# A change to a kernel

A Trainium2 kernel in Tile for eight cores. Each change is traced through the code before it is run; then its result is given, and at the end why.

## The inputs

From the reference program:

~~~python
D_MODEL = 1024
BATCH = 1
SEQ = 256
DEPTH = 1
CHUNK = 64
Q_BLOCK = 128
EPS = 1e-6
N_HEADS = 16
N_KV_HEADS = 4
HEAD_DIM = 64
ROPE_DIM = HEAD_DIM // 4
ROPE_THETA = 500000.0
IDX_HEADS = 8
IDX_DIM = 64
TOPK_MAX = 256
SSD_D_INNER = 2 * D_MODEL
SSD_HEAD_DIM = 64
SSD_HEADS = SSD_D_INNER // SSD_HEAD_DIM
SSD_GROUPS = 4
SSD_STATE = 128
SSD_CONV = 4
SSD_XBC = SSD_D_INNER + 2 * SSD_GROUPS * SSD_STATE
N_EXPERT_GROUPS = 4
EXPERTS_PER_GROUP = 8
EXPERT_TOPK = 2
EXPERT_HIDDEN = 256
Q_W = N_HEADS * HEAD_DIM
KV_W = N_KV_HEADS * HEAD_DIM
IQ_W = IDX_HEADS * IDX_DIM
SPLITS = (Q_W, KV_W, KV_W, IQ_W, IDX_DIM, IDX_HEADS, SSD_D_INNER, SSD_XBC, SSD_HEADS, D_MODEL, D_MODEL)
IN_PROJ_W = sum(SPLITS)
kernel_name = "hybrid_dsa_ssd_hiermoe_block"
~~~

The reference program's inputs, by name, type and shape, before any split over the cores:

~~~text
x: bfloat16 [1, 256, 1024]
attn_norm: bfloat16 [1, 1024]
w_in: bfloat16 [1, 1024, 9320]
q_norm: bfloat16 [1, 64]
k_norm: bfloat16 [1, 64]
idx_k_norm: bfloat16 [1, 64]
conv_w: bfloat16 [1, 4, 3072]
conv_b: bfloat16 [1, 3072]
dt_bias: bfloat16 [1, 32]
a_log: bfloat16 [1, 32]
d_skip: bfloat16 [1, 32]
ssd_norm: bfloat16 [1, 2048]
w_attn_branch: bfloat16 [1, 1024, 1024]
w_ssd_branch: bfloat16 [1, 2048, 1024]
w_out: bfloat16 [1, 1024, 1024]
ffn_norm: bfloat16 [1, 1024]
w_route_group: bfloat16 [1, 1024, 4]
b_route_group: bfloat16 [1, 4]
w_route_expert: bfloat16 [1, 1024, 32]
b_route_expert: bfloat16 [1, 32]
w_gate: bfloat16 [1, 4, 8, 1024, 256]
w_up: bfloat16 [1, 4, 8, 1024, 256]
w_down: bfloat16 [1, 4, 8, 256, 1024]
~~~

## The kernel

This version passes the check below. Parts that the changes do not touch are left out, as marked.

~~~python
import numpy as np
import concourse.bass as bass
from concourse import mybir
from concourse.kernels.custom_comms import mesh
F32 = mybir.dt.float32
BF = mybir.dt.bfloat16
ACT = mybir.ActivationFunctionType
ALU = mybir.AluOpType
AX = mybir.AxisListType
G = [list(range(8))]
C8 = ("core_a", "core_b", "hbm")
NEG = -1.0e30
EPS = 1e-6
CAP = 80
def input_shard_spec():
    return {
        "w_attn_branch": (None, C8, None),
        "w_ssd_branch": (None, C8, None),
        "w_gate": (None, ("core_a", "core_b"), "hbm", None, None),
        "w_up": (None, ("core_a", "core_b"), "hbm", None, None),
        "w_down": (None, ("core_a", "core_b"), "hbm", None, None),
    }
def _tables():
# ... lines 24 to 50 left out
    slt = np.zeros((128, 64))
# ... lines 52 to 63 left out
    cs4 = np.stack([np.tile(cos_[:, own], (1, 1, 4)) for cos_ in (cos2, sin2)], 2)
# ... lines 65 to 71 left out
    return tab, adm8, cs4.reshape(128, 4096).astype(np.float32), tabb, pair.astype(np.float32), np.tile(np.arange(1, 257), (128, 1))
def kernel(tc, ins, outs):
    nc = tc.nc
    V, S, P, T, Q = nc.vector, nc.scalar, nc.gpsimd, nc.tensor, nc.sync
# ... lines 76 to 90 left out
    with tc.sbuf_pool(name="sb", bufs=1) as sb, tc.sbuf_pool(name="sp_", bufs=12) as sp_, tc.sbuf_pool(name="lp_", bufs=4) as lp_, tc.psum_pool(name="pp", bufs=8) as pp:
        def st(name, shape, dt=F32, tag=None):
            return sb.tile(shape, dt, name=name, tag=tag or name)
        def tm(name, shape, dt=F32):
            n = int(np.prod(shape[1:])) * (4 if dt == F32 else 2)
            assert n <= 2048
            return (lp_ if n > 1024 else sp_).tile(shape, dt, name=name, tag="x")
        def ps(name, dt=F32):
            return pp.tile([128, 512 if dt == F32 else 1024], dt, name=name, tag="b")
        S.preload_act_table_set("natural_log_exp_and_others")
        xt = st("xt", [128, 2, 1024], BF, tag="xt")
# ... lines 102 to 106 left out
        S.dma_start(out=gAb[:], in_=ins["attn_norm"][0].rearrange("(k p) -> p k", p=128))
        S.dma_start(out=tabb[:, 0:128], in_=tabb_d[:, 0:128])
        wi = ins["w_in"][0].rearrange("(k p) n -> p k n", p=128)
        def wload(name, off, n, tag=None):
            w = st(name, [128, 8, n], BF, tag=tag)
            Q.dma_start(out=w[:], in_=wi[:, :, bass.ds(off, n)])
            return w
        gB1 = st("gB1", [128, 3, 64], BF)
        S.dma_start(out=gB1[:, 0, :], in_=ins["idx_k_norm"][:, :].to_broadcast([128, 64]))
        wA = st("wA", [128, 8, 848], BF, tag="wA")
        w_i = wA
        Q.dma_start(out=wA[:, :, 512:584], in_=wi[:, :, 2048:2120])
        Q.dma_start(out=wA[:, :, 584:588], in_=wi[:, :, bass.ds(pid * 4 + 7240, 4)])
        Q.dma_start(out=wA[:, :, 0:512], in_=wi[:, :, 1536:2048])
        tab = st("tab", [128, tab_np.shape[1]])
        Q.dma_start(out=tab[:], in_=tab_d[:, :])
        w_B = wload("w_B", grp * 128 + 6216, 128)
        w_C = wload("w_C", grp * 128 + 6728, 128)
        Q.dma_start(out=wA[:, :, 588:716], in_=wi[:, :, bass.ds(pid * 128, 128)])
        Q.dma_start(out=wA[:, :, 716:780], in_=wi[:, :, bass.ds(grp * 64 + 1024, 64)])
        Q.dma_start(out=wA[:, :, 780:844], in_=wi[:, :, bass.ds(grp * 64 + 1280, 64)])
# ... lines 128 to 145 left out
        Q.dma_start(out=vec[0:8, :], in_=ins["ffn_norm"][0].rearrange("(k p) -> k p", p=128))
        Q.dma_start(out=gB1[:, 1, :], in_=ins["q_norm"][:, :].to_broadcast([128, 64]))
        Q.dma_start(out=gB1[:, 2, :], in_=ins["k_norm"][:, :].to_broadcast([128, 64]))
        w_x = wload("w_x", pid * 256 + 4168, 256)
        Q.dma_start(out=tabb[:, 128:960], in_=tabb_d[:, 128:960])
        w_z = wload("w_z", pid * 256 + 2120, 256)
        w_g = st("w_g", [128, 8, 2, 128], BF)
        Q.dma_start(out=w_g[:, :, 0, :], in_=wi[:, :, bass.ds(pid * 128 + 7272, 128)])
        Q.dma_start(out=w_g[:, :, 1, :], in_=wi[:, :, bass.ds(pid * 128 + 8296, 128)])
        wa = st("wa", [128, 1024], BF)
        Q.dma_start(out=wa[:], in_=ins["w_attn_branch"][0])
        ws = st("ws", [128, 2, 1024], BF)
        Q.dma_start(out=ws[:], in_=ins["w_ssd_branch"][0].rearrange("(i p) n -> p i n", p=128))
        pair = st("pair", [128, 128])
        Q.dma_start(out=pair[:], in_=pair_d[:, :])
        iob = st("iob", [128, 256], BF)
        Q.dma_start(out=iob[:], in_=iota_d[:, :])
# ... lines 163 to 175 left out
        def loads0():
            V.memset(wgu[:, :, :, 0, 0:1], 0.0)
            V.memset(wdA[:, 0:2, 0, 0:1], 0.0)
            Q.dma_start(out=rb[:, 0:4], in_=ins["b_route_group"][:, :].to_broadcast([32, 4]))
            Q.dma_start(out=rb[:, 4:36], in_=ins["b_route_expert"][:, :].to_broadcast([32, 32]))
            Q.dma_start(out=wrb[:, :, 0:4], in_=ins["w_route_group"][0].rearrange("(k p) n -> p k n", p=128))
            Q.dma_start(out=wrb[:, :, 4:36], in_=ins["w_route_expert"][0].rearrange("(k p) n -> p k n", p=128))
            for e in range(4):
                for w, nm in ((wg[e], "w_gate"), (wu[e], "w_up")):
                    Q.dma_start(out=w, in_=ins[nm][0, 0, e].rearrange("(k p) n -> p k n", p=128))
            load_d(0)
            load_d(1)
        def load_d(e):
            Q.dma_start(out=wd[e], in_=ins["w_down"][0, 0, e].rearrange("(k p) n -> p k n", p=128))
        def loads1():
            P.memset(wdA[:, 2:4, 0, 0:1], 0.0)
            load_d(2)
            load_d(3)
        def last_trigger():
            return next(i for i in reversed(nc.cur_bb.bb.instructions) if "RemoteDMABroadcast" in type(i).__name__)
        o = 0
        def tb(n):
            nonlocal o
            a = tab[:, o:o + n]; o += n
            return a
        ident, perm, c16, s16, u0, sel, mske, msko = [tb(n) for n in (128, 128, 32, 32, 256, 32, 8, 8)]
        tri = u0[:, 0:128]
        identb, neg2 = tabb[:, 0:128], tabb[:, 128:384]
        sel3 = tabb[0:96, 384:896]
        slt = tabb[:, 896:960]
# ... lines 206 to 213 left out
        def rpow(o_, i_, shape_ap):
            P.tensor_tensor(o_, i_, shape_ap, ALU.pow)
        ET = mybir.EngineType
        def projT(name, lhs):
            p_ = ps(name)
            for k in range(8):
                for hl in range(2):
                    T.matmul(p_[:, 0:256], lhsT=lhs(k), rhs=xhl[:, k, hl, :], start=(k == 0 and hl == 0), stop=(k == 7 and hl == 1))
            return p_
        def projN(p_, t, n, w):
            for k in range(8):
                for hl in range(2):
                    T.matmul(p_[:, 0:n], lhsT=xhl[:, k, hl, t * 128:(t + 1) * 128], rhs=w(k), start=(k == 0 and hl == 0), stop=(k == 7 and hl == 1))
        gA = st("gA", [128, 8])
        xhl = st("xhl", [128, 8, 2, 256], BF)
        xohl = st("xohl", [128, 8, 2, 32], BF)
        ss = st("ss", [128, 2])
        junk = st("junk", [128, 1024], BF)
        es = st("es", [128, 2])
        ms = st("ms", [128, 2])
        rstd = st("rstd", [128, 2])
        RS = st("RS", [128, 256])
        cc = c16.rearrange("p (t d) -> p t d", t=2)
        sn = s16.rearrange("p (t d) -> p t d", t=2)
        with tc.manual_schedule(engines={ET.PE, ET.Activation, ET.DVE}):
            V.tensor_copy(gA[:], gAb[:])
            for k2 in range(4):
                tp = ps("tp", BF)
                for kk in range(2):
                    for t in range(2):
                        k = 2 * k2 + kk
                        T.transpose(tp[:, kk * 256 + t * 128:kk * 256 + (t + 1) * 128], xt[:, t, k * 128:(k + 1) * 128], identb)
                for kk in range(2):
                    k = 2 * k2 + kk
                    S.activation(xhl[:, k, 0, :], tp[:, kk * 256:(kk + 1) * 256], ACT.Copy, scale=gA[:, k:k + 1])
                for kk in range(2):
                    k = 2 * k2 + kk
# ... lines 251 to 258 left out
            for t in range(2):
                S.activation(junk[:], xt[:, t, :], ACT.Square, accum_out=ss[:, t:t + 1])
                S.activation(A1[:, t, :], pi[t][:, 0:76], ACT.Copy)
            V.tensor_scalar(ms[:], ss[:], 1.0 / 1024, EPS, op0=ALU.mult, op1=ALU.add)
            V.tensor_scalar(es[:], ms[:], EPS, None, op0=ALU.mult)
            S.activation(rstd[:], ms[:], ACT.Ln)
            S.activation(rstd[:], rstd[:], ACT.Exp, scale=-0.5)
            iqp = ps("iqp")
            for j in range(4):
                for k in range(8):
                    for hl in range(2):
                        T.matmul(iqp[:, j * 32:(j + 1) * 32], lhsT=w_i[:, k, j * 128:(j + 1) * 128], rhs=xohl[:, k, hl, :], start=(k == 0 and hl == 0), stop=(k == 7 and hl == 1))
            iqs = st("iqs", [128, 128])
            iwp = ps("iwp")
# ... lines 273 to 278 left out
            V.reduce_sum(hs1[:], sq1_[:], axis=AX.X)
            V.scalar_tensor_tensor(hs1[:], hs1[:], 1.0 / 64, es[:], op0=ALU.mult, op1=ALU.add)
            S.activation(hs1[:], hs1[:], ACT.Ln)
            S.activation(hs1[:], hs1[:], ACT.Exp, scale=-0.5)
            S.activation(iqs[:], iqp[:, 0:128], ACT.Copy)
            gBi = st("gBi", [128, 64])
            V.tensor_copy(gBi[:], gB1[:, 0, :])
# ... lines 286 to 290 left out
            for j in range(2):
                V.tensor_tensor(r2_[:, :, j * 8:j * 8 + 8], A1[:, :, 8 - j * 8:16 - j * 8], sn[:, :, j * 8:j * 8 + 8], ALU.mult)
            V.tensor_tensor(A1[:, :, 0:16], r1_[:], r2_[:], ALU.add)
            iqpp = ps("iqpp")
            T.matmul(iqpp[:, 0:128], lhsT=perm, rhs=iqs[:], start=True, stop=True)
# ... lines 296 to 304 left out
            iqT = st("iqT", [128, 128])
            V.tensor_tensor(iqT[:], iqt1[:], iqt2[:], ALU.add)
            S.activation(RS[:], rsp[:, 0:256], ACT.Copy)
            pB = projT("xp", lambda k: w_B[:, k, :])
            ikT = st("ikT", [128, 256])
            tq = ps("tq")
            for t in range(2):
                for b in range(2):
                    T.matmul(tq[b * 64:(b + 1) * 64, t * 128:(t + 1) * 128], lhsT=A1[:, t, 0:64], rhs=ident, start=True, stop=True)
            S.activation(ikT[:], tq[:, 0:256], ACT.Copy)
            vp2 = ps("vp2", BF)
            for i in range(4):
                T.transpose(vp2[:, 16 * i:16 * i + 5], rw[:, i * 128:(i + 1) * 128], identb[0:5, 0:5])
            vvc = st("vvc", [128, 4, 5])
            iws = st("iws", [128, 2])
            iwj = st("iwj", [128, 8])
            wdg = st("wdg", [128, 2, 32])
            for a, mk in enumerate((mske, msko)):
                V.scalar_tensor_tensor(iwj[:], iwp[:, 0:8], 1.0, mk, op0=ALU.mult, op1=ALU.mult, accum_out=iws[:, a:a + 1])
            for a in range(2):
                V.tensor_scalar(wdg[:, a, :], sel, iws[:, a:a + 1], None, op0=ALU.mult)
            rel = st("rel", [128, 2, 256], tag="rel")
            for a in range(2):
                sp = ps("sp")
                T.matmul(sp[:, 0:256], lhsT=iqT[a * 64:(a + 1) * 64, :], rhs=ikT[a * 64:(a + 1) * 64, :], start=True, stop=True)
                S.activation(rel[:, a, :], sp[:, 0:256], ACT.Relu)
            V.tensor_copy(vvc[:], vp2[:, 0:64].rearrange("p (i j) -> p i j", i=4)[:, :, 0:5])
            xc = st("xc", [128, 4, 260], tag="xc")
            P.memset(xc[:, :, 0:3], 0.0)
            sc = st("sc", [128, 4, 256], tag="xt")
            acc = {}
            def cv0(i, p_):
                if p_ is None:
                    V.tensor_tensor(xc[:, i, 3:259], xc[:, i, 3:259], RS[:], ALU.mult)
                else:
                    V.tensor_tensor(xc[:, i, 3:259], p_[:, 0:256], RS[:], ALU.mult)
                acc[i] = tm(f"acc{i}", [128, 256])
                S.activation(acc[i][:], xc[:, i, 0:256], ACT.Identity, scale=vvc[:, i, 0:1], bias=vvc[:, i, 4:5])
            def cvj(i, j):
                V.scalar_tensor_tensor(acc[i][:], xc[:, i, j:j + 256], vvc[:, i, j:j + 1], acc[i][:], op0=ALU.mult, op1=ALU.add)
            def cvt(i):
                th = tm(f"th{i}", [128, 256])
                S.activation(th[:], acc[i][:], ACT.Tanh, scale=0.5)
                return th
            def cvs(i, th):
                V.scalar_tensor_tensor(sc[:, i, :], th[:], 1.0, acc[i][:], op0=ALU.add, op1=ALU.mult)
            dtv = st("dtv", [128, 2, 4])
            dtA = st("dtA", [128, 2, 4])
# ... lines 353 to 357 left out
            for t in range(2):
                V.scalar_tensor_tensor(dtb[:, t, :], A1[:, t, 72:76], rstd[:, t:t + 1], hvf[:, 0, :], op0=ALU.mult, op1=ALU.add)
            dab = st("dab", [128, 2, 4])
            V.tensor_scalar(dab[:], dtb[:], -1.0, None, op0=ALU.mult)
# ... lines 362 to 368 left out
            def cproj(ks):
                for k in ks:
                    for hl in range(2):
                        T.matmul(pC[:, 0:256], lhsT=w_C[:, k, :], rhs=xhl[:, k, hl, :], start=(k == 0 and hl == 0), stop=(k == 7 and hl == 1))
            cproj(range(4))
            scp = ps("scp")
            for a in range(2):
                T.matmul(scp[0:32, 0:256], lhsT=wdg[:, a, :], rhs=rel[:, a, :], start=a == 0, stop=a == 1)
            cproj(range(4, 8))
            cvj(2, 1)
# ... lines 379 to 381 left out
            wk = st("wk", [32, 256])
            V.tensor_tensor(wk[:], scp[0:32, 0:256], adm[:], ALU.add)
            m8 = st("m8", [32, 8])
            nac = st("nac", [128, 2, 4])
            def rnd(n=1):
                for _ in range(n):
                    V.max(m8[:], wk[:])
                    V.match_replace(wk[:], m8[:], wk[:], -3.0e38)
            V.max(m8[:], wk[:])
            cvs(2, th2)
            V.match_replace(wk[:], m8[:], wk[:], -3.0e38)
            V.scalar_tensor_tensor(dtv[:], dtb[:], 0.0, dab[:], op0=ALU.max, op1=ALU.add)
            V.scalar_tensor_tensor(dtA[:], dtv[:], -1.0, Aab[:].unsqueeze(1).to_broadcast([128, 2, 4]), op0=ALU.mult, op1=ALU.mult)
            V.tensor_scalar(dth[:], dtv[:], 0.5, None, op0=ALU.mult)
# ... lines 396 to 402 left out
            T.matmul(acp[:, 0:4], lhsT=tri, rhs=dtA[:, 0, :], start=True, stop=True)
            T.matmul(acp[:, 4:8], lhsT=ones[:], rhs=dtA[:, 0, :], start=True, stop=False)
            T.matmul(acp[:, 4:8], lhsT=tri, rhs=dtA[:, 1, :], start=False, stop=True)
            att = ps("att")
            T.matmul(att[0:4, 0:256], lhsT=dtA[:, 0, :], rhs=u0, start=True, stop=False)
            T.matmul(att[0:4, 128:256], lhsT=dtA[:, 1, :], rhs=tri, start=False, stop=True)
            a3 = st("a3", [96, 256], BF)
            P.memset(a3[:], 0.0)
            ar = st("ar", [4, 256])
            px = [projT("xp", lambda k: w_x[:, k, i * 128:(i + 1) * 128]) for i in range(2)]
            V.max(m8[:], wk[:])
            cv0(3, pC)
            V.match_replace(wk[:], m8[:], wk[:], -3.0e38)
            A = st("A", [128, 2, 3, 64], tag="A")
            VP = st("VP", [128, 2, 2, 128])
            P.memset(VP[:], 0.0)
            for t in range(2):
                S.activation(A[:, t].rearrange("p h d -> p (h d)"), pq[t][:, 0:192], ACT.Copy)
            sq = tm("sq", [128, 2, 3, 64])
            P.tensor_tensor(sq[:], A[:], A[:], ALU.mult)
            for t in range(2):
                for hh in range(2):
                    S.activation(VP[:, t, hh, hh * 64:hh * 64 + 64], pq[t][:, 192:256], ACT.Copy, scale=rstd[:, t:t + 1])
            S.activation(ar[:], att[0:4, 0:256], ACT.Copy)
            V.max(m8[:], wk[:])
            cvj(3, 1)
# ... lines 429 to 431 left out
            V.max(m8[:], wk[:])
            V.scalar_tensor_tensor(hr[:], hr[:], 1.0 / 64, es[:].unsqueeze(2).to_broadcast([128, 2, 3]), op0=ALU.mult, op1=ALU.add)
            V.match_replace(wk[:], m8[:], wk[:], -3.0e38)
            cvj(3, 2)
# ... lines 436 to 439 left out
            for i in range(2):
                S.activation(xc[:, i, 3:259], px[i][:, 0:256], ACT.Copy)
            V.max(m8[:], wk[:])
            cvs(3, th3)
# ... lines 444 to 446 left out
            MB = st("MB", [128, 2, 256], BF)
            mesh.tile_mesh_allgather_device(tc, MB[:], mb[:], "R (t p) k -> S (R p) t k", sizes={"t": 2}, replica_groups=G, stream="a")
            loads0()
            gB = st("gB", [128, 3, 64])
# ... lines 451 to 467 left out
        for j in range(2):
            P.tensor_tensor(q2_[:, :, :, j * 8:j * 8 + 8], A[:, :, :, 8 - j * 8:16 - j * 8], sn[:, :, j * 8:j * 8 + 8].unsqueeze(2).to_broadcast([128, 2, 3, 8]), ALU.mult)
        P.tensor_tensor(A[:, :, :, 0:16], q1_[:], q2_[:], ALU.add)
        P.tensor_copy(a3[0:4, :], ar[:])
        P.tensor_tensor(ar[:], ar[:], a3[0:4, :], ALU.subtract)
# ... lines 473 to 477 left out
        with tc.manual_schedule(engines={ET.PE}):
            vp3 = ps("vp3", BF)
            T.transpose(vp3[:, 0:10], vec[:], identb[0:10, 0:10])
            vv = st("vv", [128, 10])
            V.tensor_copy(vv[:], vp3[:, 0:10])
# ... lines 483 to 485 left out
            for k in range(8):
                T.transpose(op_[:, k * 32:(k + 1) * 32], xo[:, k * 128:(k + 1) * 128], identb[0:32, 0:32])
            S.activation(xoT[:].rearrange("p k q -> p (k q)"), op_[:, 0:256], ACT.Copy)
            zs = st("zs", [128, 2, 256], tag="junk")
            for i in range(2):
                zp = projT("zp", lambda k: w_z[:, k, i * 128:(i + 1) * 128])
                zz = tm(f"zz{i}", [128, 256])
                V.tensor_tensor(zz[:], zp[:, 0:256], RS[:], ALU.mult)
                zt = tm(f"zt{i}", [128, 256])
                S.activation(zt[:], zz[:], ACT.Tanh, scale=0.5)
                V.scalar_tensor_tensor(zs[:, i, :], zt[:], 1.0, zz[:], op0=ALU.add, op1=ALU.mult)
            hT = st("hT", [64, 3, 256])
            tq2 = ps("tq2")
# ... lines 499 to 504 left out
            V.tensor_copy(hT[:, 0:2, :].rearrange("p h n -> p (h n)"), tq2[0:64, :])
            S.activation(hT[:, 2, :], tk2[0:64, 0:256], ACT.Copy)
            yap = ps("yap")
            nm_ = st("nm_", [128, 2, 2]); sm_ = st("sm_", [128, 2, 2]); rc_ = st("rc_", [128, 2, 2])
            lps, pes = [], []
            for t in range(2):
                n = 128 * (t + 1)
                lp = ps("lp")
                T.matmul(lp[:, 0:2 * n], lhsT=identb, rhs=MB[:, t, 0:n].unsqueeze(1).to_broadcast([128, 2, n]), start=True, stop=False)
                for h in range(2):
                    T.matmul(lp[:, h * n:(h + 1) * n], lhsT=hT[:, h, t * 128:(t + 1) * 128], rhs=hT[:, 2, 0:n], start=False, stop=h == 1)
                lps.append(lp)
            for t in range(2):
# ... lines 518 to 532 left out
            T.matmul(gp2[:, 0:128], lhsT=sc[:, 2, 128:256], rhs=sc[:, 3, 128:256], start=True, stop=True)
            S.activation(Gs[:, 0:256], gp[:, 0:256], ACT.Copy, scale=0.25)
            S.activation(Gs[:, 256:384], gp2[:, 0:128], ACT.Copy, scale=0.25)
            Xd = st("Xd", [128, 2, 256], tag="xo")
            for t in range(2):
# ... lines 538 to 545 left out
            for h in range(4):
                bp = ps("bp")
                T.matmul(bp[:, 0:256], lhsT=sel3[:, h * 128:(h + 1) * 128], rhs=a3[:], start=True, stop=False)
                T.matmul(bp[:, 256:384], lhsT=sel3[:, h * 128:(h + 1) * 128], rhs=a3[:, 128:256], start=False, stop=False)
                T.matmul(bp[:, 0:128], lhsT=identb, rhs=neg2[:, 0:128], start=False, stop=False)
                T.matmul(bp[:, 256:384], lhsT=identb, rhs=neg2[:, 0:128], start=False, stop=True)
                S.activation(dec4[:, h, 0:256], bp[:, 0:256], ACT.Exp, bias=nac[:, 0, h:h + 1])
                S.activation(dec4[:, h, 256:384], bp[:, 256:384], ACT.Exp, bias=nac[:, 1, h:h + 1])
            gsx = st("gsx", [128, 2, 8, 32])
            GT = st("GT", [128, 2, 8, 32])
            def gate(a):
                gz = tm(f"gz{a}", [128, 256])
                V.tensor_tensor(gz[:], gpp[:, 0:256], RS[:], ALU.mult)
                S.activation(gsx[:, a].rearrange("p s (t q) -> p t s q", t=2), gz[:].rearrange("p (t s q) -> p t s q", t=2, s=8), ACT.Tanh, scale=0.5)
                mesh.tile_mesh_alltoall_device(tc, GT[:, a], gsx[:, a], "R p S f -> S p R f", replica_groups=G, stream=f"g{a}")
            gpp = ps("gpp")
            pTs = []
            for h in range(2):
                for k in range(4 * h, 4 * h + 4):
                    for hl in range(2):
                        T.matmul(gpp[:, 0:256], lhsT=w_g[:, k, 0, :], rhs=xhl[:, k, hl, :], start=(k == 0 and hl == 0), stop=(k == 7 and hl == 1))
                pt = ps("pt")
                T.transpose(pt[:, 0:128], pes[0][:, h, :], ident)
# ... lines 569 to 571 left out
                if h:
                    S.activation(pT[:], pt[:, 0:384], ACT.Copy)
                else:
                    V.tensor_copy(pT[:], pt[:, 0:384])
                pTs.append(pT)
            yS = st("yS", [128, 2, 2, 256], BF)
            ysq = st("ysq", [128, 2, 256], tag="rel")
            def ypart(i):
                yp = ps("yp")
                for h2 in range(2):
                    h = 2 * i + h2
                    dec = dec4[:, h, :]
                    (P if h >= 2 else V).tensor_tensor(dec, dec, Gs[:], ALU.mult)
                    oo = yp[h2 * 64:(h2 + 1) * 64, :]
                    T.matmul(oo[:, 0:256], lhsT=Xd[:, 0, h * 64:(h + 1) * 64], rhs=dec[:, 0:256], start=True, stop=False)
                    T.matmul(oo[:, 128:256], lhsT=Xd[:, 1, h * 64:(h + 1) * 64], rhs=dec[:, 256:384], start=False, stop=True)
                ya_ = tm(f"ya{i}", [128, 256])
                V.scalar_tensor_tensor(ya_[:], sc[:, i, :], Dc[:, i:i + 1], yp[:, 0:256], op0=ALU.mult, op1=ALU.add)
                V.tensor_tensor(ya_[:], ya_[:], zs[:, i, :], ALU.mult)
                S.activation(yS[:, i, 0, :], ya_[:], ACT.Copy, scale=gS[:, i:i + 1])
                P.tensor_tensor(ysq[:, i, :], ya_[:], ya_[:], ALU.mult)
                V.scalar_tensor_tensor(yS[:, i, 1, :], ya_[:], gS[:, i:i + 1], yS[:, i, 0, :], op0=ALU.mult, op1=ALU.subtract)
            ypart(0)
            for h in range(2):
                pT = pTs[h]
                T.matmul(yap[:, 0:256], lhsT=VP[:, 0, h, :], rhs=pT[:, 0:256], start=h == 0, stop=False)
                T.matmul(yap[:, 128:256], lhsT=VP[:, 1, h, :], rhs=pT[:, 256:384], start=False, stop=h == 1)
            yA = st("yA", [128, 2, 256], BF)
            S.activation(yA[:, 0, :], yap[:, 0:256], ACT.Copy)
            V.tensor_tensor(yA[:, 1, :], yap[:, 0:256], yA[:, 0, :], ALU.subtract)
        PR = st("PR", [128, 2, 2, 2, 2, 512], BF, tag="big")
        pw = [[st("pw00", [128, 2, 2, 512], BF, tag="xc"), st("pw01", [128, 2, 2, 512], BF, tag="w_x")],
              [st("pw10", [128, 2, 2, 512], BF, tag="w_z"), st("pw11", [128, 2, 2, 512], BF, tag="xt")]]
        sso = st("sso", [128, 2])
        SSo = st("SSo", [128, 2])
        rk = st("rk", [128, 2])
        sS = st("sS", [128, 2, 2, 16], BF)
        wrf = st("wrf", [128, 8, 36])
        sel16 = slt[:, 0:16]
        m1 = st("m1", [128, 8, 32])
        MG = st("MG", [128, 8, 2, 32], BF)
# ... lines 613 to 615 left out
        HT = st("HT", [128, 2, 8, 128], BF, tag="xo4")
        sq1 = tm("sq1", [128, 8, 32])
        hg = tm("hg", [128, 8, 32])
        def partial(b, hf, lhs, w, n, mid=None):
            for t in range(2):
                pp_ = ps("pp_")
                for j in range(n):
                    for hl in range(2):
                        T.matmul(pp_[:], lhsT=lhs(j, hl)[:, t * 128:(t + 1) * 128], rhs=w(j)[:, hf * 512:(hf + 1) * 512], start=(j == 0 and hl == 0), stop=(j == n - 1 and hl == 1))
                d_ = pw[b][hf][:, t]
                S.activation(d_[:, 0, :], pp_[:], ACT.Copy)
                V.tensor_tensor(d_[:, 1, :], pp_[:], d_[:, 0, :], ALU.subtract)
                if t == 0 and mid is not None:
                    mid()
            mesh.tile_mesh_alltoall_device(tc, PR[:, b, hf].rearrange("p t a n -> p (t a n)"), pw[b][hf][:].rearrange("p t a n -> p (t a n)"), "R (S q) f -> S (R q) f", replica_groups=G, stream=f"p{b}{hf}")
        def core_sum(b, hf):
            mp_ = ps("mp_")
            for d in range(4):
                for t in range(2):
                    terms = [(0, sS[:, t, 0, :]), (1, sS[:, t, 0, :]), (0, sS[:, t, 1, :])] if b else [(0, sel16), (1, sel16)]
                    for n, (hl, r_) in enumerate(terms):
                        T.matmul(mp_[:, d * 32 + t * 16:d * 32 + t * 16 + 16], lhsT=PR[:, b, hf, t, hl, d * 128:(d + 1) * 128], rhs=r_, start=n == 0, stop=n == len(terms) - 1)
            dd = slice(hf * 4, hf * 4 + 4)
            mv = mp_[:, 0:128].rearrange("p (d q) -> p d q", d=4)
            V.scalar_tensor_tensor((mm if b else m1)[:, dd, :], GT[:, b, dd, :], 1.0, mv, op0=ALU.add, op1=ALU.mult)
            if b:
                V.tensor_tensor(mm[:, dd, :], mm[:, dd, :], m1[:, dd, :], ALU.add)
                S.activation(MG[:, dd, 0, :], mm[:, dd, :], ACT.Copy)
                V.tensor_tensor(MG[:, dd, 1, :], mm[:, dd, :], MG[:, dd, 0, :], ALU.subtract)
        def warm(n):
            wp = ps("wp")
            for k in range(n):
                T.matmul(wp[:, 0:256], lhsT=xhl[:, 0, 0, 0:128], rhs=xhl[:, 0, 0, :], start=k == 0, stop=k == n - 1)
        rman = tc.manual_schedule(engines={ET.PE, ET.Activation, ET.DVE})
        rman.__enter__()
        if True:
# ... lines 652 to 660 left out
            V.tensor_copy(sso[:], sspp[:, 0:2])
            mesh.tile_mesh_alltoall_device(tc, SSo[:], sso[:], "R (S q) f -> S (R q) f", replica_groups=G, stream="q")
            partial(1, 0, *fs_)
            gate(0)
            rkp = ps("rkp")
            def rkm():
                T.matmul(rkp[:, 0:2], lhsT=pair[:], rhs=SSo[:], start=True, stop=True)
                V.tensor_scalar(rk[:], rkp[:, 0:2], 1.0 / 512, 4 * EPS, op0=ALU.mult, op1=ALU.add)
                rpow(rk[:], rk[:], mhalf[:, 0:2])
            partial(1, 1, *fs_)
# ... lines 671 to 673 left out
            for t in range(2):
                V.scalar_tensor_tensor(sS[:, t, 1, :], sel16, rk[:, t:t + 1], sS[:, t, 0, :], op0=ALU.mult, op1=ALU.subtract)
            gpp = projT("gpp", lambda k: w_g[:, k, 1, :])
            gate(1)
            with tc.issue_after(last_trigger()):
                loads1()
            S.activation(wrf[:], wrb[:], ACT.Copy)
            trib = st("trib", [128, 128], BF)
            S.activation(trib[:], tri, ACT.Copy)
            core_sum(0, 0)
            core_sum(0, 1)
# ... lines 685 to 689 left out
            for rh in range(2):
                for dh in range(2):
                    for d in range(4):
                        for R in range(4 * rh, 4 * rh + 4):
                            T.matmul(xps[dh][:, d * 64:(d + 1) * 64], lhsT=wo[:, R, (4 * dh + d) * 128:(4 * dh + d + 1) * 128], rhs=MG[:, R].rearrange("p a q -> p (a q)"), start=(R == 0 and d == 0), stop=(R == 7 and d == 3))
            for dh in range(2):
                dd = slice(4 * dh, 4 * dh + 4)
                xv = xps[dh][:, 0:256].rearrange("p (d a q) -> p d a q", d=4, a=2)
                V.scalar_tensor_tensor(x1[:, dd, :], xv[:, :, 0, :], 0.5, xoT[:, dd, :], op0=ALU.mult, op1=ALU.add)
                V.scalar_tensor_tensor(x1[:, dd, :], xv[:, :, 1, :], 0.5, x1[:, dd, :], op0=ALU.mult, op1=ALU.add)
                V.tensor_tensor(h16[:, dd, :], x1[:, dd, :], gF[:, dd].unsqueeze(2).to_broadcast([128, 4, 32]), ALU.mult)
                mesh.tile_mesh_allgather_device(tc, HT[:, dh], h16[:, dd, :].rearrange("p d q -> p (d q)"), "R p f -> S p R f", replica_groups=G, stream=f"h{dh}")
                S.activation(sq1[:, dd, :], x1[:, dd, :], ACT.Square)
            V.tensor_tensor(hg[:], x1[:], gF.unsqueeze(2).to_broadcast([128, 8, 32]), ALU.mult)
# ... lines 704 to 707 left out
            r1 = st("r1", [32, 1])
            V.tensor_scalar(r1[:], np_[0:32, 0:1], 1.0 / 1024, EPS, op0=ALU.mult, op1=ALU.add)
            rpow(r1[:], r1[:], mhalf[0:32, 0:1])
            rp = ps("rp")
# ... lines 712 to 714 left out
            for d in range(8):
                T.transpose(htp[0:32, d * 128:(d + 1) * 128], h16[:, d, :], identb)
            htk = st("htk", [32, 1024], BF)
            S.activation(htk[:], htp[0:32, :], ACT.Copy)
            rd = st("rd", [32, 32])
            V.tensor_scalar(rd[:], ident[0:32, 0:32], r1[:], None, op0=ALU.mult)
            ap0 = ps("ap_")
            for k in range(4):
                T.matmul(ap0[:, 0:256], lhsT=wg[0][:, k, 0:128], rhs=HT[:, 0, :, k * 32:(k + 1) * 32], start=k == 0, stop=False)
            rpb = ps("rpb")
            T.matmul(rpb[:, 0:32], lhsT=ones[0:32, :], rhs=rd[:], start=True, stop=True)
            r1f = st("r1f", [128, 32])
            S.activation(r1f[:], rpb[:, 0:32], ACT.Copy)
        R1 = st("R1", [128, 8, 32], tag="RS")
        mesh.tile_mesh_allgather_device(tc, R1[:], r1f[:], "R p f -> S p R f", replica_groups=G, stream="r")
        lg = st("lg", [32, 36])
        V.scalar_tensor_tensor(lg[:], rp[0:32, 0:36], r1[:], rb[:], op0=ALU.mult, op1=ALU.add)
        gm = st("gm", [32, 4])
        V.reduce_max(gm[:, 0:1], lg[:, 0:4], axis=AX.X)
# ... lines 734 to 738 left out
        el = st("el", [32, 32])
        V.tensor_tensor(el[:].rearrange("p (g e) -> p g e", g=4), lg[:, 4:36].rearrange("p (g e) -> p g e", g=4), goh[:].unsqueeze(2).to_broadcast([32, 4, 8]), ALU.add)
        t8 = st("t8", [32, 8])
        V.max(t8[:], el[:])
# ... lines 743 to 745 left out
        SEL = st("SEL", [128, 2, 33], BF)
        with tc.issue_after(last_trigger()):
          mesh.tile_mesh_allgather_device(tc, SEL[:], sm[:], "R (t p) k -> S (R p) t k", sizes={"t": 2}, replica_groups=G, stream="m")
        HTK = st("HTK", [128, 2, 1024], BF, tag="w_g")
        with tc.issue_after(last_trigger()):
            mesh.tile_mesh_allgather_device(tc, HTK[:], htk[:], "R (t p) k -> S (R p) t k", sizes={"t": 2}, replica_groups=G, stream="t")
        nv = st("nv", [32, 4])
        V.tensor_scalar(nv[:, 0:1], t8[:, 0:1], -1.0, None, op0=ALU.mult)
        S.activation(nv[:, 1:2], t8[:, 1:2], ACT.Exp, bias=nv[:, 0:1])
        V.tensor_scalar(nv[:, 1:2], nv[:, 1:2], 1.0, gm[:, 2:3], op0=ALU.add, op1=ALU.mult)
        V.reciprocal(nv[:, 2:3], nv[:, 1:2])
        V.tensor_scalar(nv[:, 2:3], nv[:, 2:3], 0.5, None, op0=ALU.mult)
# ... lines 758 to 764 left out
        CW = st("CW", [128, 2, 33])
        mesh.tile_mesh_allgather_device(tc, CW[:], cwt[:], "R (t p) k -> S (R p) t k", sizes={"t": 2}, replica_groups=G, stream="w")
        mkf = st("mkf", [128, 2])
        mkr = st("mkr", [128, 2])
# ... lines 769 to 776 left out
        def gate_up(e, f, first=None):
            pr = []
            for w in (wg[e], wu[e]):
                ap_ = first or ps("ap_")
                ks = range(4, 8) if first else range(8)
                first = None
                for k in ks:
                    T.matmul(ap_[:, 0:256], lhsT=w[:, k, f * 128:(f + 1) * 128], rhs=HT[:, k // 4, :, (k % 4) * 32:(k % 4 + 1) * 32], start=k == 0, stop=k == 7)
                pr.append(ap_)
            return pr
        def tok(ap):
            return ap.rearrange("p (r t q) -> p r t q", r=8, t=2)
        def act_a(pr, e, f):
            gg = tm(f"eg{e}{f}", [128, 256])
            V.tensor_tensor(gg[:], pr[0][:, 0:256], R1f, ALU.mult)
            th = tm(f"eth{e}{f}", [128, 256])
            S.activation(th[:], gg[:], ACT.Tanh, scale=0.5)
            return gg, th
        def act_b(gg, th, pr, a, f):
            V.scalar_tensor_tensor(th[:], th[:], 1.0, gg[:], op0=ALU.add, op1=ALU.mult)
            V.tensor_tensor(a[:, f, :].rearrange("p (t r q) -> p r t q", t=2, r=8), tok(th[:]), tok(pr[1][:, 0:256]), ALU.mult)
        def down(e, a, t, hf):
            dn_ = ps("dn")
            for f in range(2):
                T.matmul(dn_[:], lhsT=a[:, f, t * 128:(t + 1) * 128], rhs=wd[e][:, f, hf * 512:(hf + 1) * 512], start=f == 0, stop=f == 1)
            return dn_
        def weights(sfx):
            cwo = st(f"cwo{sfx}", [128, 2, 4])
            V.tensor_copy(cwo[:], CW[:, :, bass.ds(pidv * 4, 4)])
            cwr = st(f"cwr{sfx}", [128, 2, 4])
            V.tensor_tensor(cwr[:], cwo[:], CW[:, :, 32:33].to_broadcast([128, 2, 4]), ALU.mult)
            return cwo, cwr
        pr0 = gate_up(0, 0, ap0)
        a00 = act_a(pr0, 0, 0)
        V.reduce_max(mkb[:, 2:4], SEL[:, :, bass.ds(pidv * 4 + 1, 3)], axis=AX.X)
        pr1 = [ps("ap_") for _ in range(2)]
        def half(i, ks):
            for k in ks:
                T.matmul(pr1[i][:, 0:256], lhsT=(wg, wu)[i][0][:, k, 128:256], rhs=HT[:, k // 4, :, (k % 4) * 32:(k % 4 + 1) * 32], start=k == 0, stop=k == 7)
        half(0, range(8))
        pc = ps("pc")
        T.matmul(pc[:, 0:3], lhsT=trib[:], rhs=mkb[:, 2:5], start=True, stop=False)
        T.matmul(pc[:, 0:3], lhsT=onesb[:], rhs=mkb[:, 1:4], start=False, stop=False)
        T.matmul(pc[:, 0:3], lhsT=onesb[:], rhs=mkb[:, 0:3], start=False, stop=True)
        V.tensor_tensor(mkr[:], mkb[:, 2:4], SEL[:, :, 32], ALU.mult)
        a01 = act_a(pr1, 0, 1)
        half(1, range(8))
        V.tensor_copy(cnt[:], pc[0:1, 2:3])
        V.tensor_copy(pos[:], pc[:, 0:3])
        for t in range(2):
            V.tensor_scalar(p1r[:, t, :], iob[:, 0:CAP], pos[:, t:t + 1], mkr[:, t:t + 1], op0=ALU.is_equal, op1=ALU.mult)
        act_b(*a00, pr0, a0, 0)
        act_b(*a01, pr1, a0, 1)
        V.tensor_copy(mkf[:], mkb[:, 2:4])
        rman.__exit__(None, None, None)
        w0 = st("w0", [128, 2, 1], BF)
        cwb = st("cwb", [128, 2, 3], BF)
        nc.gpsimd.tensor_tensor(w0[:], CW[:, :, bass.ds(pidp * 4, 1)], CW[:, :, 32:33], ALU.mult)
        nc.gpsimd.tensor_copy(cwb[:], CW[:, :, bass.ds(pidp * 4 + 1, 3)])
        xl = st("xl", [128, 2, 8, 32], BF, tag="ws")
        nc.gpsimd.tensor_copy(xl[:, 0], x1[:])
        nc.gpsimd.tensor_tensor(xl[:, 1], x1[:], xl[:, 0], ALU.subtract)
        ENG = (ET.PE, ET.Activation, ET.DVE)
        cv = nc.values_load(cnt[0:1, 0:1], engines=ENG, min_val=0, max_val=256)
        po = [st("po0", [128, 2, 512], BF, tag="xc"), st("po1", [128, 2, 512], BF, tag="w_x")]
        PO = [st("PO0", [128, 2, 512], BF, tag="w_z"), st("PO1", [128, 2, 512], BF, tag="xt")]
        with tc.If(cv > CAP) as cmp_:
            _, cwr = weights("o")
            yacc = st("yacc", [128, 2, 1024], tag="xhl")
            for e in range(4):
                if e:
                    a = st("aov", [128, 2, 256], BF)
                    for f in range(2):
                        pr = gate_up(e, f)
                        act_b(*act_a(pr, e, f), pr, a, f)
                else:
                    a = a0
                for t in range(2):
                    for hf in range(2):
                        hs = slice(hf * 512, (hf + 1) * 512)
                        dn_ = down(e, a, t, hf)
                        if e == 0:
                            V.tensor_scalar(yacc[:, t, hs], dn_[:], cwr[:, t, e:e + 1], None, op0=ALU.mult)
                        else:
                            V.scalar_tensor_tensor((po[hf][:, t, :] if e == 3 else yacc[:, t, hs]), dn_[:], cwr[:, t, e:e + 1], yacc[:, t, hs], op0=ALU.mult, op1=ALU.add)
        with cmp_.Else():
            with tc.manual_schedule(engines={ET.PE, ET.Activation, ET.DVE}):
                hs_ = st("hs_", [128, 8, CAP], BF, tag="wa")
                for kh in range(2):
                    g_ = ps("g_")
                    for k in range(4):
                        for t in range(2):
                            T.matmul(g_[:, k * CAP:(k + 1) * CAP], lhsT=HTK[:, t, (4 * kh + k) * 128:(4 * kh + k + 1) * 128], rhs=p1r[:, t, :], start=t == 0, stop=t == 1)
                    o_ = hs_[:, 4 * kh:4 * kh + 4, :].rearrange("p k n -> p (k n)")
                    S.activation(o_, g_[:, 0:4 * CAP], ACT.Copy)
                cb = ps("cb")
                for t in range(2):
                    T.matmul(cb[:, t * 128:(t + 1) * 128], lhsT=w0[:, t, :].to_broadcast([128, 128]), rhs=identb, start=t == 0, stop=t == 1)
                a0s = st("a0s", [128, 2, 256], BF)
                V.tensor_tensor(a0s[:], a0[:], cb[:, 0:256].unsqueeze(1).to_broadcast([128, 2, 256]), ALU.mult)
                for t in range(2):
                    V.tensor_scalar(p01[:, t, :], iob[:, 0:CAP], pos[:, t:t + 1], mkf[:, t:t + 1], op0=ALU.is_equal, op1=ALU.mult)
                dc, ub = [], [None, None, None, cb]
                cws = st("cws", [128, 3, CAP], tag="w_C")
                acts = {}
                for e in range(1, 5):
                    if e < 4:
                        u_ = ub[e] = ub[e] or (ub[1] if e == 2 else ps("u_"))
                        for f in range(2):
                            for gi, w in enumerate((wg[e], wu[e])):
                                c0 = (2 * f + gi) * CAP
                                for k in range(8):
                                    T.matmul(u_[:, c0:c0 + CAP], lhsT=w[:, k, f * 128:(f + 1) * 128], rhs=hs_[:, k, :], start=k == 0, stop=k == 7)
                        uv = u_[:, 0:4 * CAP].rearrange("p (f g n) -> p f g n", f=2, g=2)
                        th = tm(f"ct{e}", [128, 2, CAP])
                        S.activation(th[:], uv[:, :, 0, :], ACT.Tanh, scale=0.5)
                        V.scalar_tensor_tensor(th[:], th[:], 1.0, uv[:, :, 0, :], op0=ALU.add, op1=ALU.mult)
                        V.tensor_tensor(th[:], th[:], uv[:, :, 1, :], ALU.mult)
                        if e == 1:
                            scs = {}
                            def dense0(t, hf):
                                scs[t, hf] = ps("sc_")
                                for f in range(2):
                                    T.matmul(scs[t, hf][:], lhsT=a0s[:, f, t * 128:(t + 1) * 128], rhs=wd[0][:, f, hf * 512:(hf + 1) * 512], start=f == 0, stop=False)
                            dense0(0, 0)
                            dense0(1, 0)
                            for j in range(3):
                                for t in range(2):
                                    T.matmul(cb[:, j * CAP:(j + 1) * CAP], lhsT=cwb[:, t, j:j + 1].to_broadcast([128, 128]), rhs=p01[:, t, :], start=t == 0, stop=t == 1)
                            for t in range(2):
                                T.matmul(cb[0:CAP, 256 + t * 128:384 + t * 128], lhsT=p01[:, t, :], rhs=identb, start=True, stop=True)
                            S.activation(cws[:].rearrange("p e n -> p (e n)"), cb[:, 0:3 * CAP], ACT.Copy)
                            S.activation(ptT[0:CAP].rearrange("p t n -> p (t n)"), cb[0:CAP, 256:512], ACT.Copy)
                            for i in range(2):
                                dc.append(ps("dc"))
                        a = st(f"ac{e}", [128, 2, CAP], BF)
                        V.tensor_tensor(a[:], th[:], cws[:, e - 1, :].unsqueeze(1).to_broadcast([128, 2, CAP]), ALU.mult)
                        acts[e] = a
                    if e == 4:
                        dense0(0, 1)
                    if e > 1:
                        for hf in range(2):
                            for f in range(2):
                                T.matmul(dc[hf][0:CAP, :], lhsT=acts[e - 1][:, f, :], rhs=wd[e - 1][:, f, hf * 512:(hf + 1) * 512], start=e == 2 and f == 0, stop=e == 4 and f == 1)
                dense0(1, 1)
                S.activation(dcb[0:CAP, 0, :], dc[0][0:CAP, :], ACT.Copy)
                V.tensor_copy(dcb[0:CAP, 1, :], dc[1][0:CAP, :])
                for hf in range(2):
                    for t in range(2):
                        T.matmul(scs[t, hf][:], lhsT=ptT[0:CAP, t, :], rhs=dcb[0:CAP, hf, :], start=False, stop=True)
                    S.activation(po[hf][:, 0, :], scs[0, hf][:], ACT.Copy)
                    V.tensor_copy(po[hf][:, 1, :], scs[1, hf][:])
        with tc.manual_schedule(engines={ET.PE, ET.Activation, ET.DVE}):
            for hf in range(2):
                mesh.tile_mesh_alltoall_device(tc, PO[hf][:].rearrange("p t n -> p (t n)"), po[hf][:].rearrange("p t n -> p (t n)"), "R (S q) f -> S (R q) f", replica_groups=G, stream=f"o{hf}")
            fo = st("fo", [32, 1024], BF)
            fps = []
            for hf in range(2):
                fp = ps("fp")
                for d in range(4):
                    for h in range(2):
                        T.matmul(fp[0:32, d * 128:(d + 1) * 128], lhsT=xl[:, h, hf * 4 + d, :], rhs=identb, start=d == 0 and h == 0, stop=False)
                fps.append(fp)
            FO = st("FO", [32, 2, 8, 512], BF, tag="big")
            ov = out.rearrange("(t r q) n -> t q r n", t=2, r=8)
            for hf in range(2):
                fp = fps[hf]
                for t in range(2):
                    T.matmul(fp[0:32, :], lhsT=slt[:, t * 32:(t + 1) * 32], rhs=PO[hf][:, t, :], start=False, stop=t == 1)
                hs = slice(hf * 512, (hf + 1) * 512)
                if hf:
                    S.activation(fo[:, hs], fp[0:32, :], ACT.Copy)
                else:
                    V.tensor_copy(fo[:, hs], fp[0:32, :])
                mesh.tile_mesh_allgather_device(tc, FO[:, hf], fo[:, hs], "R p f -> S p R f", replica_groups=G, stream=f"f{hf}")
                for t in range(2):
                    Q.dma_start(out=ov[t][:, :, hs], in_=FO[t * 16:(t + 1) * 16, hf])
~~~

## The check

Each version is built for the chip and then run in the instruction-level simulator with its race detector on. The run must end, and the outputs must be finite and agree with the reference within bounds. A version can fail by a data race, a semaphore race, a deadlock, NaN or inf, wrong values, a read of memory that it has not written, or a refusal by the build. The simulator fills memory that was never written with NaN and refuses most reads of bytes that still belong to an earlier tile. Tile gives a tile its slot at its first write; tiles of one tag take their slots in the order in which the code first writes them, while other ready work may be reordered; a deadlock over slots is found when the kernel is built.

## Change 1, to the kernel above

~~~diff
--- before.py
+++ after.py
@@ -838,8 +838,8 @@
         nc.gpsimd.tensor_tensor(xl[:, 1], x1[:], xl[:, 0], ALU.subtract)
         ENG = (ET.PE, ET.Activation, ET.DVE)
         cv = nc.values_load(cnt[0:1, 0:1], engines=ENG, min_val=0, max_val=256)
-        po = [st("po0", [128, 2, 512], BF, tag="xc"), st("po1", [128, 2, 512], BF, tag="w_x")]
-        PO = [st("PO0", [128, 2, 512], BF, tag="w_z"), st("PO1", [128, 2, 512], BF, tag="xt")]
+        po = [st(f"po{i}", [128, 2, 256], BF, tag=t) for i, t in enumerate(("junk", "w_x", "xc", "A"))]
+        PO = [st(f"PO{i}", [128, 2, 256], BF, tag=t) for i, t in enumerate(("w_z", "xt", "rel", "RS"))]
         with tc.If(cv > CAP) as cmp_:
             _, cwr = weights("o")
             yacc = st("yacc", [128, 2, 1024], tag="xhl")
@@ -858,7 +858,9 @@
                         if e == 0:
                             V.tensor_scalar(yacc[:, t, hs], dn_[:], cwr[:, t, e:e + 1], None, op0=ALU.mult)
                         else:
-                            V.scalar_tensor_tensor((po[hf][:, t, :] if e == 3 else yacc[:, t, hs]), dn_[:], cwr[:, t, e:e + 1], yacc[:, t, hs], op0=ALU.mult, op1=ALU.add)
+                            for i in range(2):
+                                ci, cs = slice(i * 256, (i + 1) * 256), slice(hf * 512 + i * 256, hf * 512 + (i + 1) * 256)
+                                V.scalar_tensor_tensor((po[2 * hf + i][:, t, :] if e == 3 else yacc[:, t, cs]), dn_[:, ci], cwr[:, t, e:e + 1], yacc[:, t, cs], op0=ALU.mult, op1=ALU.add)
         with cmp_.Else():
             with tc.manual_schedule(engines={ET.PE, ET.Activation, ET.DVE}):
                 hs_ = st("hs_", [128, 8, CAP], BF, tag="wa")
@@ -924,30 +926,32 @@
                 for hf in range(2):
                     for t in range(2):
                         T.matmul(scs[t, hf][:], lhsT=ptT[0:CAP, t, :], rhs=dcb[0:CAP, hf, :], start=False, stop=True)
-                    S.activation(po[hf][:, 0, :], scs[0, hf][:], ACT.Copy)
-                    V.tensor_copy(po[hf][:, 1, :], scs[1, hf][:])
+                    for i in range(2):
+                        cs = slice(i * 256, (i + 1) * 256)
+                        S.activation(po[2 * hf + i][:, 0, :], scs[0, hf][:, cs], ACT.Copy)
+                        V.tensor_copy(po[2 * hf + i][:, 1, :], scs[1, hf][:, cs])
         with tc.manual_schedule(engines={ET.PE, ET.Activation, ET.DVE}):
-            for hf in range(2):
-                mesh.tile_mesh_alltoall_device(tc, PO[hf][:].rearrange("p t n -> p (t n)"), po[hf][:].rearrange("p t n -> p (t n)"), "R (S q) f -> S (R q) f", replica_groups=G, stream=f"o{hf}")
+            for i in range(4):
+                mesh.tile_mesh_alltoall_device(tc, PO[i][:].rearrange("p t n -> p (t n)"), po[i][:].rearrange("p t n -> p (t n)"), "R (S q) f -> S (R q) f", replica_groups=G, stream=f"o{i}")
             fo = st("fo", [32, 1024], BF)
             fps = []
-            for hf in range(2):
+            for i in range(4):
                 fp = ps("fp")
-                for d in range(4):
+                for d in range(2):
                     for h in range(2):
-                        T.matmul(fp[0:32, d * 128:(d + 1) * 128], lhsT=xl[:, h, hf * 4 + d, :], rhs=identb, start=d == 0 and h == 0, stop=False)
+                        T.matmul(fp[0:32, d * 128:(d + 1) * 128], lhsT=xl[:, h, i * 2 + d, :], rhs=identb, start=d == 0 and h == 0, stop=False)
                 fps.append(fp)
-            FO = st("FO", [32, 2, 8, 512], BF, tag="big")
+            FO = st("FO", [32, 4, 8, 256], BF, tag="big")
             ov = out.rearrange("(t r q) n -> t q r n", t=2, r=8)
-            for hf in range(2):
-                fp = fps[hf]
+            for i in range(4):
                 for t in range(2):
-                    T.matmul(fp[0:32, :], lhsT=slt[:, t * 32:(t + 1) * 32], rhs=PO[hf][:, t, :], start=False, stop=t == 1)
-                hs = slice(hf * 512, (hf + 1) * 512)
-                if hf:
-                    S.activation(fo[:, hs], fp[0:32, :], ACT.Copy)
+                    T.matmul(fps[i][0:32, 0:256], lhsT=slt[:, t * 32:(t + 1) * 32], rhs=PO[i][:, t, :], start=False, stop=t == 1)
+                cs = slice(i * 256, (i + 1) * 256)
+                if i % 2:
+                    V.tensor_copy(fo[:, cs], fps[i][0:32, 0:256])
                 else:
-                    V.tensor_copy(fo[:, hs], fp[0:32, :])
-                mesh.tile_mesh_allgather_device(tc, FO[:, hf], fo[:, hs], "R p f -> S p R f", replica_groups=G, stream=f"f{hf}")
-                for t in range(2):
-                    Q.dma_start(out=ov[t][:, :, hs], in_=FO[t * 16:(t + 1) * 16, hf])
+                    S.activation(fo[:, cs], fps[i][0:32, 0:256], ACT.Copy)
+                mesh.tile_mesh_allgather_device(tc, FO[:, i], fo[:, cs], "R p f -> S p R f", replica_groups=G, stream=f"f{i}")
+            for i in range(4):
+                for t, q in enumerate((Q, S)):
+                    q.dma_start(out=ov[t][:, :, i * 256:(i + 1) * 256], in_=FO[t * 16:(t + 1) * 16, i])
~~~

### Trace

**Step 1. The hunks, in order.**
- Hunk 1: `po` becomes four tiles `[128, 2, 256]` BF on tags `junk`, `w_x`, `xc`, `A`. `PO` becomes four on `w_z`, `xt`, `rel`, `RS`.
- Hunk 2: in the overflow branch each `scalar_tensor_tensor` splits into two of 256 columns; at `e == 3` they write `po[2 * hf + i]`.
- Hunk 3a: in the Else branch the copies out of `scs[t, hf]` split into 256-column halves.
- Hunk 3b: four all-to-alls `o0` to `o3`, and four `fp` banks with two column blocks each.
- Hunk 3c: `FO` becomes `[32, 4, 8, 256]`. Four `slt` sums, copies and all-gathers `f0` to `f3` follow, then eight output DMAs, half of them on `S`.

**Step 2. Sizes of the reused slots.** A new tile takes 2·256·2 = 1024 bytes per partition. `junk` holds 1024·2 = 2048 bytes. `A` is 2·3·64·4 = 1536. `rel` is 2048. `RS` is 256·4 = 1024, an exact fit. `w_x`, `w_z`, `xt` and `xc` hold 4096 or more. No slot grows. `FO` is 4·8·256·2 = 16384 bytes, the same as before, and `PR` on `big` is 16·512·2 = 16384. Space does not change.

**Step 3. Who last uses each slot?** A tile first written on a one-slot tag waits for every accessor of its predecessor, so the danger is an old tile read after the new one's first write.
- `junk`: `junk`, then `zs`. `zs` is read in `V.tensor_tensor(ya_[:], ya_[:], zs[:, i, :], ALU.mult)` inside `ypart`. Call `ypart(0)` is printed; the call for 1 is left out, but `yS[:, 1]` feeds the SSD partials, so it precedes them and the branch.
- `A`: its printed uses end with the rope writes, and the `hT` transposes (partly left out) feed the attention before the branch.
- `xc`: `xc`, then `pw00`, sent by `p00`. Only `po2` follows now.
- `w_x`: `pw01`, then `po1`, as before.
- `rel`: `rel`, then `ysq`, which belongs to the SSD norm statistic sent on stream `q`.
- `RS`: `RS`, then `R1`. This needs its own step. Whether a left-out line puts another tile on one of these tags cannot be told here.

**Step 4. Does `PO3` on `RS` overwrite `R1` while it is needed?** `R1` receives stream `r`, and `R1f`, whose definition is left out and is presumably a view of it, is read by `act_a`. The overflow branch calls `act_b(*act_a(pr, e, f), pr, a, f)` for `e` = 1..3, so this read lies inside the If. The first writer of `PO3` is `tile_mesh_alltoall_device(tc, PO[i]...)` at `i = 3`, after both branches. The If is scheduled as one unit, so the slot passes on after it. The Else branch forms no `R1f` product. No printed read of `R1` follows `PO3`.

**Step 5. Can that slot order close a cycle between cores?** `PO3` can be announced as ready only once the core has left its branch. A peer sending `o3` also has its `po3` only after its own branch. No branch contains a collective, and the gathers whose results the branches read stand before `tc.If`, so each core reaches the end of its branch without waiting for a peer's branch, even when one takes overflow and another does not. The streams then run `o0`, `o1`, `o2`, `o3` in one order everywhere. This closes because the branches depend on no peer's branch.

**Step 6. First write of `po` inside a branch.** Each of the two branches writes all four. Overflow at `e == 3`: `t` 0,1 × `hf` 0,1 × `i` 0,1 gives indices 0,1,2,3 for both `t`, so every byte is covered. Else: `hf` 0 gives 0,1; `hf` 1 gives 2,3; ACT writes row `t` = 0 and DVE `t` = 1. Nothing is left unwritten before the send.

**Step 7. Overflow arithmetic.** For `hf = 1, i = 1`: `ci` = 256..512 and `cs` = 768..1024. Input `dn_[:, ci]` pairs with `yacc[:, t, cs]`, which is the same output column. `e == 0` still fills `yacc[:, t, hs]` over the full 512. One operand is PSUM and the other SBUF, so the limit of one PSUM tensor input per VectorE instruction holds. The scalar is a `[128, 1]` fp32 and output starts are element-aligned.

**Step 8. Else copies and banks.** `scs[0, hf]` is read twice by ACT and `scs[1, hf]` twice by DVE. These are different PSUM tiles and so different banks. Both matmuls with `stop=True` precede the reads, and the two reads of one bank sit on one engine. No collision arises.

**Step 9. Four `fp` banks.** Entering the tail, the Else branch can have had eight banks: four `scs`, two `dc`, `cb`, one `u_`. All are consumed by ACT or DVE copies in the branch; none waits for `fp`. Four new banks out of eight fit even though all four are opened before any is read. The PE matmuls also need `xl`, written by Pool from `x1`, with no dependence on the tail.

**Step 10. Accumulation flags.** For `i = 0`: `d = 0, h = 0` has `start=True`, clears the bits of the bank on quadrant 0 and writes columns 0..127. `d = 0, h = 1` adds. `d = 1, h = 0` has `start=False` on clear bits, so it overwrites 128..255; `h = 1` adds. The Trainium skill's PSUM page states exactly this overwrite where the bit is clear. Then `slt` for `t` 0,1 adds over `[0:32, 0:256]`, all set. The read takes only 0:256; columns 256..511 stay unwritten and unread. Block index `i * 2 + d`: 0,1 at `i` 0; 4,5 at `i` 2; 6,7 at `i` 3. Columns `i*256 + d*128` match the `xl` block times 128.

**Step 11. Exchange shapes.** `po[i]` flattened is `[128, 512]`, S = 8, q = 16, and the receive row is `R*16 + q`, as with the wider form. `PO[i][:, t, :]` is `[128, 256]`, matching the output width. Stream names `o2`, `o3`, `f2`, `f3` collide with none of the printed ones. The printed streams go from 18 to 22. How many semaphores a stream takes is not printed, so a limit of the library cannot be ruled out or asserted.

**Step 12. `fo`, `FO` and the output.** ACT writes `fo` blocks 0 and 2, DVE blocks 1 and 3, each before its own gather; the bytes are disjoint. `FO[:, i]` is `[32, 8, 256]`, matching `S p R f`. Output `ov[t][:, :, 256i : 256i+256]` is `[16, 8, 256]` and the source `FO[t*16:(t+1)*16, i]` is the same. Four `i` and two `t` cover all 1024 columns and both row halves once.

**Step 13. The DMAs on `S`.** ACT is a manually ordered queue here, so could a DMA waiting for `f0` hold back a copy that a peer needs? The output loop comes after the whole `fo` loop: ACT's copies for `i` 0 and 2 are issued first. Whichever engine carries the triggers, their code position also precedes the DMAs. Both queues carry plain, non-casting BF copies, provided `out` is BF as the passing version's `Q` copy already requires. The eight DRAM regions are disjoint.

**Step 14. Weighing.** No printed line gives a fault. The riskiest new access is the remote write of `PO3` into `R1`'s slot; it closes because the last `act_a` read is inside the If and the all-to-all is after it. What remains is an unseen user of a reused tag and the cost of four more streams. The forecast is that this version will pass.

Verdict before the run: it passes the check (chance of passing: 77 in 100).

### Result

The version passed the check.

## Why change 1 passed

A near version deadlocked:

~~~text
concourse.bass_interp.DeadlockException: Deadlock detected!
Tile po3_1440 (needed by I-1663, InstTensorScalarPtr from kernel.py::863) is waiting for a slot of tag 'w_g' of pool 'sb' (bufs=1); all of that tag's slots are held by HTK_1325.
If the tiles on a line above must be live at the same time, raise bufs= for their tag or give some of them another tag.
Core 0, ins I-2231, BassTileRelease from test.py::544 deadlocked waiting for instruction I-1663, InstTensorScalarPtr from kernel.py::863 to complete in instruction I-2231
Core 0, ins I-2231, BassTileRelease from test.py::544 deadlocked waiting for instruction I-1673, InstTensorScalarPtr from kernel.py::863 to complete in instruction I-2231
[cut]
~~~

From that version to this one:

~~~diff
--- before.py
+++ after.py
@@ -839,5 +839,5 @@
         ENG = (ET.PE, ET.Activation, ET.DVE)
         cv = nc.values_load(cnt[0:1, 0:1], engines=ENG, min_val=0, max_val=256)
-        po = [st(f"po{i}", [128, 2, 256], BF, tag=t) for i, t in enumerate(("junk", "w_x", "xc", "w_g"))]
+        po = [st(f"po{i}", [128, 2, 256], BF, tag=t) for i, t in enumerate(("junk", "w_x", "xc", "A"))]
         PO = [st(f"PO{i}", [128, 2, 256], BF, tag=t) for i, t in enumerate(("w_z", "xt", "rel", "RS"))]
         with tc.If(cv > CAP) as cmp_:
~~~

The easiest break is the slot of `po3`. Its first write in code order is in the overflow arm, `po[2 * hf + i][:, t, :] if e == 3`, so the tile that holds its tag must be released before the `If`, which an accessor in the `Else` arm prevents.

The line that keeps this right is the tag list `("junk", "w_x", "xc", "A")`. The printed uses of tile `A` are the copy from `pq`, the square and the rope writes, all before `tc.If`. The lines that feed `hT` are partly left out.

The near version gave `po3` the tag `w_g`. Its holder is `HTK`, which the `Else` arm still reads in `lhsT=HTK[:, t, ...]`. `HTK` cannot be released until those matmuls, and they are traced after the overflow arm that waits for the slot. The message names this: `po3_1440`, needed by I-1663 (`InstTensorScalarPtr`), waits for tag `w_g`, "held by HTK_1325". I-1673 is likely the later `po3` write, for the other `t`.

The deciding rule comes from the message and the stated slot rule: with `bufs=1` the slot passes only after every accessor of the old tile. Tile found this while building, so nothing reached a chip.

The trace in hindsight. The forecast was right. Step 3 decided it: it states that the new tile waits "for every accessor of its predecessor" and places the uses of `A` before the branch. Its closure for `A` and `junk` rested partly on left-out lines, the `hT` transposes and the second `ypart` call. It did not say that the `po` tiles are first written in the overflow arm while the `Else` arm is still to come, which is what broke the near version; step 14 ranked `PO3` on `RS` as riskiest instead. Recounted, the slot sizes, the 16384 bytes of `FO` and `PR`, the eight banks and the 18 to 22 printed streams all hold. One phrase of step 9 is inexact: the bank of `u_` is consumed by the Tanh activation and by DVE products, not by copies, though it is still freed inside the branch. The pass settles the doubts about an unseen user of a reused tag and about four more streams, for the build and simulator only.

To carry over. When a tile first written in an `If` arm is moved to another tag with one slot, check that the tile holding that tag has no accessor in the `Else` arm, none in the first arm either if it is also used outside the `If`, and none after the join that depends on the branch or is ordered behind it, since it must be released before the first arm's write.
